# A change to a kernel

A Trainium2 kernel in raw Bass. Each change is traced through the code before it is run; then its result is given, and at the end why.

## The inputs

From the reference program:

~~~python
D_MODEL = 1024
BATCH = 1
SEQ = 256
DEPTH = 2
N_HEADS = 16
HEAD_DIM = D_MODEL // N_HEADS
N_MIXERS = 2
DILATED_GROUPS = ((128, 1), (512, 4), (2048, 16))
N_DIL_GROUPS = len(DILATED_GROUPS)
N_KV_HEADS = 4
Q_PER_KV = N_HEADS // N_KV_HEADS
Q_BLOCK = 128
GRID_W = 64
ROPE_THETA = 10000.0
D_FF = (7 * D_MODEL) // 2
N_EXPERTS = 8
TOP_K = 2
N_MOD = 6
EPS = 1e-6
NEG_INF = -1e30
kernel_name = 'hybrid_dilated_axial_moe_encoder'
_drawn_inputs = setup_inputs
def setup_inputs(seed: int = 0) -> dict:
    key = jax.random.key(seed)
    ks = jax.random.split(key, 18)
    f32 = jnp.float32
    D = D_MODEL
    def nrm(k, shape, fan_in):
        return jax.random.normal(k, shape, f32) * (fan_in ** -0.5)
    return {
        'x': jax.random.normal(ks[0], (BATCH, SEQ, D), f32),
        'c': jax.random.normal(ks[1], (BATCH, D), f32),
        'mod_w': nrm(ks[2], (DEPTH, D, N_MOD * D), D),
        'mod_b': 0.02 * jax.random.normal(ks[3], (DEPTH, N_MOD * D), f32),
        'norm_g': 1.0 + 0.02 * jax.random.normal(ks[4], (DEPTH, 4, D), f32),
        'l0_w_in': nrm(ks[5], (D, N_DIL_GROUPS * 3 * D), D),
        'l0_w_out': nrm(ks[6], (D, D), D),
        'l0_ffn_w_gate': nrm(ks[7], (D, D_FF), D),
        'l0_ffn_w_up': nrm(ks[8], (D, D_FF), D),
        'l0_ffn_w_down': nrm(ks[9], (D_FF, D), D_FF),
        'l1_w_in': nrm(ks[10], (D, D + 2 * N_KV_HEADS * HEAD_DIM), D),
        'l1_q_norm_g': 1.0 + 0.02 * jax.random.normal(ks[11], (HEAD_DIM,), f32),
        'l1_k_norm_g': 1.0 + 0.02 * jax.random.normal(ks[12], (HEAD_DIM,), f32),
        'l1_w_out': nrm(ks[13], (D, D), D),
        'l1_router_w': nrm(ks[14], (D, N_EXPERTS), D),
        'l1_exp_w_gate': nrm(ks[15], (N_EXPERTS, D, D_FF), D),
        'l1_exp_w_up': nrm(ks[16], (N_EXPERTS, D, D_FF), D),
        'l1_exp_w_down': nrm(ks[17], (N_EXPERTS, D_FF, D), D_FF),
    }
def setup_inputs(seed=0):
    import zlib
    import numpy as np
    out = dict(_drawn_inputs(seed))
    spreads = {}
    factors = {'l1_q_norm_g': 3.654, 'l1_k_norm_g': 3.653}
    for name, (base, spread) in spreads.items():
        noise = np.random.default_rng([zlib.crc32(name.encode()), seed]).standard_normal(out[name].shape)
        drawn = base * np.exp(spread * noise) if base else spread * noise
        out[name] = __import__('jax').numpy.asarray(drawn.astype(out[name].dtype))
    for name, factor in factors.items():
        out[name] = (out[name] * factor).astype(out[name].dtype)
    return out
~~~

## The kernel

This version passes the check below. Parts that the changes do not touch are left out, as marked.

~~~python
from contextlib import ExitStack
import numpy as np
import concourse.bass as bass
from concourse import mybir
F32 = mybir.dt.float32
F32R = mybir.dt.float32r
BF16 = mybir.dt.bfloat16
I32 = mybir.dt.int32
ALU = mybir.AluOpType
ACT = mybir.ActivationFunctionType
AX = mybir.AxisListType.X
DGE_RING = 3072
# ... lines 13 to 20 left out
P = 128
D = 1024
T = 256
NT = T // P
KC = D // P
NH = 16
DH = D // NH
NKV = 4
# ... lines 29 to 31 left out
FF = 3584
NE = 8
NEXTRA = 6
HP = P // 2
# ... lines 36 to 38 left out
BANK = 512
# ... lines 40 to 50 left out
NHALF = FF // 256
# ... lines 52 to 56 left out
NF = FF // 512
PASSES = ("S", "L", "S", "S", "S", "S", "M", "M")
ORDER = (7, 0, 3, 4, 5, 6, 1, 2)
FIRST_M = 6
SPILL = ((0, 64), (0, 192), (1, 192), (2, 64), (3, 64), (4, 64), (5, 64), (6, 128), (7, 128))
NS = len(SPILL)
LOOPS = NE + NEXTRA
def has_a(kind):
    return kind in "ML"
def has_b(kind):
    return kind in "SL"
def steps_a(q):
    return NF * sum(has_a(kind) for kind in (PASSES + ("M",))[:q])
WIDE = 1
def sequence():
    steps = [(0, i) for i in range(NF)]
    wide = 0
# ... lines 74 to 80 left out
SEQ = sequence()
def steps_b(q, i):
    return sum(has_b(PASSES[u]) for u, _ in SEQ[:SEQ.index((q, i))])
def wide_before(n):
    return sum(u == WIDE for u, _ in SEQ[:n])
def gathers(q):
    return sum(has_a(kind) + has_b(kind) for kind in (PASSES + ("M",))[:q])
# ... lines 88 to 90 left out
C_ID, C_ONE, C_UP, C_IOTA, C_DESC, C_EI, C_ORDER, C_SPILL = 0, 128, 256, 384, 512, 520, 528, 536
C_COS, C_SIN, C_DIST = 548, 676, 804
SEEN = T + 2 * P
NCONST = C_DIST + NT * SEEN
# ... lines 95 to 127 left out
def build(nc, dram, out):
    ctx = ExitStack()
    with ctx:
        def sb(name, shape, dt=F32):
            return ctx.enter_context(nc.sbuf_tensor(name, shape, dt))
        def sem(name):
            return ctx.enter_context(nc.semaphore(name))
# ... lines 135 to 142 left out
        ahi = sb("ahi", [P, KC, T], F32R)
        alo = sb("alo", [P, KC, T], F32R)
        gb = sb("gb", [P, D])
        cst = sb("cst", [P, NCONST])
# ... lines 147 to 150 left out
        acol = sb("acol", [P, 4, KC])
# ... lines 152 to 189 left out
        hhb = sb("hhb", [P, 4, P], F32R)
        xgb = arena[:, 12544:13056].rearrange("p (k t) -> p k t", k=KC)
# ... lines 192 to 195 left out
        xg = arena[:, 7168:8192].rearrange("p (k t) -> p k t", k=KC)
        Sel = arena[:, 8192:8448].rearrange("p (t s) -> p t s", t=NT)
        Sg = arena[:, 8448:8704].rearrange("p (t s) -> p t s", t=NT)
        SgT = arena[:, 8704:8960]
# ... lines 200 to 222 left out
        sel_x, part_x = scratch(430, NEXTRA * NS), scratch(490, 2 * NEXTRA * NS)
        base_x, first_x = scratch(600, NEXTRA), scratch(610, 2 * NEXTRA)
# ... lines 225 to 228 left out
        ps = ctx.enter_context(nc.psum_tensor("ps", [P, 8 * BANK], F32))
        def bank(b, a=0, z=BANK):
            return ps[:, b * BANK + a:b * BANK + z]
# ... lines 232 to 283 left out
        t_done = sem("t_done")
        hhi_done = sem("hhi_done")
# ... lines 286 to 297 left out
        selT = sem("selT")
        selT_e = sem("selT_e")
        gath = sem("gath")
        xg_done = sem("xg_done")
# ... lines 302 to 312 left out
        ghi_done = sem("ghi_done")
        glo_done = sem("glo_done")
# ... lines 315 to 317 left out
        def shift_of(k):
            return mcol[:, (k // 2) * 6 + (k % 2) * 3, :]
# ... lines 320 to 336 left out
        def waits(eng, s, value):
            if not isinstance(value, int) or value > 0:
                eng.wait_ge(s, value)
# ... lines 340 to 346 left out
        def _(sp):
            def fetch(s, rr, src, dims):
                waits(sp, lo_done, s - RAW + 1 + 6 * rr)
# ... lines 350 to 359 left out
            def first_vector(V):
                for kc in range(KC):
                    m = KC * V + kc
                    waits(sp, mod_used, m - FIRST + 1)
# ... lines 364 to 373 left out
            sp.dma_start(cst[:, C_DIST:NCONST], dram["consts"][:, C_DIST:NCONST]).then_inc(dist_landed, 16)
# ... lines 375 to 398 left out
            def e_down(e, i, s, rr):
                waits(sp, lo_done, s + 1 - RAW + 1 + 6 * rr)
# ... lines 401 to 454 left out
        def _(pool):
            def fetch_vector(layer, v):
                for kc in range(KC):
                    waits(pool, mod_used, 48 * layer + 8 * v + kc - MRAW + 1)
# ... lines 459 to 472 left out
        def _(act):
            def high(s, rr=0):
                act.wait_ge(landed[s % RAW], 16 * (s // RAW + 1) + 16 * rr)
                waits(act, hi_used, s - SPL + 1 + 6 * rr)
                waits(act, lo_done, s - SPL + 1 + 6 * rr)
                act.activation(whi[s % SPL][:, :], raw[s % RAW][:, :], ACT.Copy).then_inc(hi_done, 1)
            def squares(c, srcs, wait_for=None):
                act.activation(warm[:, :], ones[:, 0:1], ACT.Sqrt)
                for tt in range(NT):
# ... lines 482 to 486 left out
                    act.activation(rms[:, c, tt:tt + 1], ss[:, c, tt:tt + 1], ACT.Sqrt,
                                   bias=eps[:, 0:1]).then_inc(sqrt_done, 1)
            def modulated(k, split=True):
                act.wait_ge(acol_done, k + 1)
                for q in range(4):
                    if q < 2:
                        act.wait_ge(xT_done, 4 * k + q + 1)
                        for j in range(2):
                            kc = 2 * q + j
                            ins = act.activation(*in_order(k, kc, bank(turned_bank(k, q), j * T, j * T + T)), ACT.Identity,
                                                 bias=shift_of(k)[:, kc:kc + 1], scale=acol[:, k, kc:kc + 1])
                        ins.then_inc(ht_done, 1)
                    if split:
# ... lines 500 to 503 left out
                        act.activation(ahi[:, 2 * q:2 * q + 2, :], ht[:, 2 * q:2 * q + 2, :],
                                       ACT.Copy).then_inc(ahi_done, 1)
            def gate_row(k):
                act.wait_ge(gbp_done, k + 1)
                act.activation(gb[:, :], ps[:, 4 * BANK:6 * BANK], ACT.Copy).then_inc(gb_done, 1)
# ... lines 509 to 512 left out
            act.dma_start(cst[:, 0:C_DIST], dram["consts"][:, 0:C_DIST]).then_inc(vectors, 16)
# ... lines 514 to 530 left out
            def turned_high(q, pairs):
                act.wait_ge(o_done, pairs)
                act.activation(ahi[:, 2 * q:2 * q + 2, :], oT[:, 2 * q:2 * q + 2, :], ACT.Copy).then_inc(ahi_done, 1)
            def evacuate_qkv(s):
# ... lines 535 to 537 left out
                if n == 0:
                    waits(act, s_done, 4 * (quarter - 1))
# ... lines 540 to 542 left out
                else:
                    waits(act, pv_done, 4 * (quarter - 1))
                    ins = act.activation(V0[quarter % 2][:, :, g, :], src.rearrange("p (t c) -> p t c", t=NT), ACT.Copy)
                ins.then_inc(qkv_evac, 1)
            def exponentials(u):
                act.wait_ge(nm_done, u + 1)
                for r in range(2):
                    ins = act.activation(SB[u % 3][:, r, :], SB[u % 3][:, r, :], ACT.Exp,
                                         bias=nm[:, 2 * u + r:2 * u + r + 1],
                                         accum_out=den[:, 2 * u + r:2 * u + r + 1])
                ins.then_inc(e_done, 1)
            def copy_turned(u):
                act.wait_ge(pt_done, u + 1)
                act.activation(PT[:, u % 2, :, :].rearrange("p r k -> p (r k)"), ps[:, 4 * BANK:6 * BANK],
                               ACT.Copy).then_inc(pte_a, 1)
            def copy_output(pair):
                act.wait_ge(pv_done, 2 * pair + 2)
                act.activation(oT[:, pair, :], bank(6, pair % 2 * T, pair % 2 * T + T), ACT.Copy).then_inc(o_done, 1)
# ... lines 561 to 606 left out
            def silu(f, used):
                act.wait_ge(w_used, used)
                waits(act, h_ready, f)
                act.activation(sgl, bank(4), ACT.Silu).then_inc(silu_done, 1)
            def hidden_high(f):
                act.wait_ge(t_done, f + 1 - NHALF)
                act.activation(hhi[:, :], bank(6), ACT.Copy).then_inc(hhi_done, 1)
            def dense_high(f, used):
                act.wait_ge(h_ready, f + 1)
                act.wait_ge(w_used, used)
                act.activation(hhi[:, :], hsb, ACT.Copy).then_inc(hhi_done, 1)
# ... lines 618 to 636 left out
            for k in range(N_IN1):
# ... lines 638 to 642 left out
                act.activation(qkv[:, :, k * 256:k * 256 + 256], bank(k % 2).rearrange("p (t c) -> p t c", t=NT),
                               ACT.Copy).then_inc(in1_evac, 1)
# ... lines 645 to 656 left out
            for t in range(20):
                if t < 16:
                    u = t
                    act.wait_ge(nm_done, 16 + u + 1)
                    for r in range(2):
                        ins = act.activation(P1[:, u % 3, r * T:r * T + T], bank(2 * (u % 2) + r, 0, T), ACT.Exp,
                                             bias=nm[:, 2 * u + r:2 * u + r + 1],
# ... lines 664 to 667 left out
                if t >= 5 and t % 2:
                    i = (t - 5) // 2
                    act.wait_ge(pv_done, 16 + 2 * i + 2)
                    act.activation(oT[:, i, :], bank(6 + i % 2, 0, T), ACT.Copy).then_inc(o_done, 1)
# ... lines 672 to 677 left out
            def evacuate_gather(dst, hi, n, b, unit, earlier):
                act.wait_ge(gath, unit)
                waits(act, glo_done, earlier)
                for kc in range(KC):
                    ins = act.activation(dst[:, kc, :], ps[:, b * BANK + kc * n:b * BANK + (kc + 1) * n], ACT.Identity,
                                         bias=shift_of(3)[:, kc:kc + 1], scale=acol[:, 3, kc:kc + 1])
                ins.then_inc(xg_done, 1)
# ... lines 685 to 690 stand in the diff
                unit = gathers(q) + p
                if has_a(PASSES[q]):
                    unit = unit + 1
                    same = q == FIRST_M + 1
                    evacuate_gather(xg, None if same else ahi[:, :, 0:P], P, b, unit, unit - 1)
# ... lines 696 to 702 stand in the diff
                    act.wait_ge(w_used, s)
                    act.activation(ye, ps[:, 0:2 * BANK], ACT.Copy).then_inc(ye_done, 1)
                if before is not None and has_b(PASSES[before[0]]):
                    n = steps_b(*before) + 1
                    act.wait_ge(tb_done, n)
                    act.activation(sb_s, bank(7, 0, 4 * HP), ACT.Silu).then_inc(sb_silu, 1)
                    act.wait_ge(hb_done, n)
                    act.activation(hhb[:, :, 0:HP], sb_h, ACT.Copy).then_inc(bhi_done, 1)
                if has_a(kind):
                    silu(NHALF + steps_a(q) + i + rr, s + 2 + 6 * rr)
                high(s + 1 + SPL, rr)
                if has_b(kind):
                    act.wait_ge(w_used, s + 2)
                    act.activation(sb_g, bank(2), ACT.Copy).then_inc(gb_copied, 1)
                if early:
                    early()
                if before is not None and has_a(PASSES[before[0]]):
                    hidden_high(NHALF + steps_a(before[0]) + before[1] + rr)
                high(s + 2 + SPL, rr)
                if has_b(kind):
                    act.wait_ge(w_used, s + 4)
# ... lines 724 to 731 stand in the diff
            def expert_pass(q, p=0, final=False):
                rr = NF * p
                aside = {}
                if not final:
                    aside[5] = lambda: evacuate_gathers(q + 1, 2, p)
                    aside[6] = lambda: high_again(p, tile_of(q, 6), rr)
                for i in range(1, NF):
                    step(q, i, (q, i - 1), rr, 5 if final and i == NF - 1 else 6, aside.get(i))
                if final:
                    hidden_high(NHALF + steps_a(q) + NF - 1 + rr)
                    gate_row(3)
                    act.wait_ge(w_used, tile_of(q + 1, 0) + 2 + 6 * rr)
                else:
                    step(q + 1, 0, (q, NF - 1), rr)
                    act.wait_ge(w_used, tile_of(q + 1, 1) + 6 * rr)
                act.activation(ye, ps[:, 0:2 * BANK], ACT.Copy).then_inc(ye_done, 1)
# ... lines 748 to 762 stand in the diff
            loops = act.value_load(ids[0:1, LOOPS:LOOPS + 1], min_val=1, max_val=NEXTRA + 1)
            with act.Fori(0, loops) as p:
                expert_pass(FIRST_M, p)
            expert_pass(FIRST_M, loops, True)
            squares(7, [yacc[:, tt, :] for tt in range(NT)],
                    [(y_add, 4 * (FIRST_M + loops) - 1), (y_add, 4 * (FIRST_M + loops) + 1)])
            for c in (1, 3):
                store(act, c)
        @block.tensor
        def _(pe):
# ... lines 773 to 816 left out
            def column_sums(V, b=7):
                pe.wait_ge(mod_used, 8 * V + 8)
                waits(pe, mcol_done, V)
# ... lines 820 to 868 left out
            def scores(u):
# ... lines 870 to 872 left out
                waits(pe, sb_done, 2 * u)
# ... lines 874 to 881 left out
            def turn(u):
                pe.wait_ge(pn_done, u + 1)
                waits(pe, pte_a, u)
# ... lines 885 to 888 left out
            def values(u):
                quarter, pair, tt = u // 4, u // 2, u % 2
                pe.wait_ge(pte_a, u + 1)
                if tt == 0:
                    waits(pe, o_done, pair - 1)
# ... lines 894 to 901 left out
            for quarter in range(NQ):
                u = 4 * (quarter - 1)
                for k in range(N_QKV):
                    s = N_QKV * quarter + k
                    waits(pe, qkv_evac, s - 1)
# ... lines 907 to 952 left out
            def down_tile(f, s, rr, last=False):
                pe.wait_ge(hlo_done, f + 1)
                ready(s, rr)
                for tt in range(NT):
                    for n in range(2):
                        for k in range(2):
                            fc = 2 * k + tt
# ... lines 960 to 980 left out
            pe.wait_ge(h_ready, NHALF)
# ... lines 982 to 1065 left out
            def gather_block(sel, n, b):
# ... lines 1067 to 1069 left out
                                        sel[:, tt, :], start=(tt == 0), stop=(tt == 1))
                ins.then_inc(gath, 1)
            def gather(q, b, p=0):
                pe.wait_ge(sel_done, q + 1 + p)
                if has_a(PASSES[q]):
                    gather_block(Sel, P, b)
                    b += 2
                if has_b(PASSES[q]):
# ... lines 1078 to 1086 stand in the diff
                for dst, stat, a, stop in low:
                    ins = pe.matmul(dst, stat, wlo[s % SPL][:, a:a + BANK], start=False, stop=stop, skip_group_check=True)
                ins.then_inc(w_used, 1)
            def half_bank(b):
                return ps[0:HP, b * BANK:(b + 1) * BANK]
            def expert_tiles(q, ba, bb, s, rr, between=None):
                for k in range(2):
                    if k and between:
                        between()
                    high, low = [], []
                    for kk in range(4):
                        kc, a = 4 * k + kk, kk * BANK
                        first, last = kc == 0, kc == KC - 1
# ... lines 1100 to 1106 left out
            def folded_T(n):
                pe.wait_ge(ub_copied, n)
                waits(pe, hb_done, n - 1)
                for at, half in ((0, sb_g), (4 * HP, sb_u)):
                    for fc in range(4):
                        ins = pe.matmul(bank(7, at + fc * HP, at + fc * HP + HP), half[:, fc * P:fc * P + P], fold,
                                        start=True, stop=True)
                ins.then_inc(tb_done, 1)
            def downs(q, i, s, rr, after=None):
                wide = q == WIDE
                if has_a(PASSES[q]):
# ... lines 1118 to 1128 stand in the diff
                            first, last = (i == 0 or wide) and fc == 0, (i == NF - 1 or wide) and fc == 3
                            if has_a(PASSES[q]):
                                y = bank((4 if wide else 0) + n)
                                h_hi, h_lo = hhi[:, fc * P:fc * P + P], hlo[:, fc * P:fc * P + P]
                                high += [(y, h_hi, a, first), (y, h_lo, a, False)]
# ... lines 1134 to 1142 stand in the diff
                from_q = [(SgT, ye)]
                if q == FIRST_M - 1:
                    from_q += [(SgTl[:, 0:2 * P], yea), (SgTl[:, 2 * P:4 * P], yeb)]
                if tt and after_first:
                    pe.wait_ge(y_add, 4 * (q - 2 + p) + 3)
                for n in range(2):
                    for k, (gates, y) in enumerate(from_q):
# ... lines 1150 to 1152 left out
            def turn_gates(q, b, p=0):
                pe.wait_ge(sg_done, q + 1 + p)
                at = 0
                for here, gates in ((has_a(PASSES[q]), Sg), (has_b(PASSES[q]), Sgb)):
                    for tt in range(NT if here else 0):
                        ins = pe.transpose(bank(b, at, at + P), gates[:, tt, :], ident)
                        at += P
                ins.then_inc(selT, 1)
            def step(q, i, before, p=0, middle=None, n=0):
                s, kind, rr = tile_of(q, i), PASSES[q], NF * p
                fold_before = None
                if before is not None and has_b(PASSES[before[0]]):
                    pe.wait_ge(gb_copied, steps_b(*before) + 1)
                    fold_before = lambda: folded_T(steps_b(*before) + 1)
                if i == 0:
                    pe.wait_ge(glo_done, gathers(q + 1) + p)
                if has_a(kind):
                    pe.wait_ge(silu_done, NHALF + steps_a(q) + i + rr)
                added = 4 * wide_before(n - 1) if n else 0
                waits(pe, yb_add, added - 3)
                if q == WIDE:
                    waits(pe, yb_add, added)
                    pe.wait_ge(y_add, 1 + 4 * ((i + 1) // 2))
                expert_tiles(q, 4, 2, s, rr, fold_before)
                if before is not None and has_a(PASSES[before[0]]):
                    hidden_T(NHALF + steps_a(before[0]) + before[1] + rr)
                if middle:
                    waits(pe, yb_add, added)
                    middle()
                waits(pe, yb_add, added - 2)
                expert_tiles(q, 5, 3, s + 2, rr)
                if before is None:
                    return
                if before[1] == 0 and before[0] != WIDE:
# ... lines 1187 to 1207 stand in the diff
                    if i == 4:
                        return lambda: turn_gates(q, 7, p)
                    return (lambda: gather_next(q, p)) if i == 5 and not final else None
                if i == 5:
                    return lambda: (turn_gates(q, 6), gather_next(q) if q == FIRST_M - 1 else None)
                return None
            def expert_pass(q, p=0, final=False):
# ... lines 1215 to 1233 left out
            pe.wait_ge(y_add, 4 * (FIRST_M - 1 + loops) + 1)
# ... lines 1235 to 1238 left out
        def _(dve):
            def low(s, rr=0):
                dve.wait_ge(hi_done, s + 1 + 6 * rr)
                waits(dve, w_used, s - SPL + 1 + 6 * rr)
                dve.tensor_tensor(wlo[s % SPL][:, :], raw[s % RAW][:, :], whi[s % SPL][:, :].bitcast(F32),
                                  ALU.subtract).then_inc(lo_done, 1)
            def mod_tile(V, kc):
# ... lines 1246 to 1253 left out
                if kc == 0:
                    waits(dve, colsum, V)
                    dve.tensor_scalar(acc[:, :], src, c, None, ALU.mult).then_inc(mod_used, 1)
                else:
                    dve.wait_ge(mod_used, 8 * V + kc)
                    dve.scalar_tensor_tensor(acc[:, :], src, c, acc[:, :], ALU.mult, ALU.add).then_inc(mod_used, 1)
# ... lines 1260 to 1267 left out
            def modulation(k):
                dve.wait_ge(mcol_done, k // 2 * 6 + k % 2 * 3 + 2)
                dve.scalar_tensor_tensor(acol[:, k, :], scale_of(k), 1.0, norm_of(k, 0), ALU.add,
                                         ALU.mult).then_inc(acol_done, 1)
            def normalise(c, n):
                for tt in range(NT):
                    root(c, tt)
                    dve.tensor_scalar(xo[:, tt, :], xs[:, tt, :], rstd[:, c, tt:tt + 1], None,
                                      ALU.mult).then_inc(xn_done, 1)
# ... lines 1277 to 1285 left out
            def low_stationary(k):
                for q in range(4):
                    dve.wait_ge(ahi_done, 4 * k + q + 1)
                    dve.tensor_tensor(alo[:, 2 * q:2 * q + 2, :], ht[:, 2 * q:2 * q + 2, :],
                                      ahi[:, 2 * q:2 * q + 2, :].bitcast(F32), ALU.subtract).then_inc(alo_done, 1)
            def diagonals(sub):
                dve.wait_ge(mcol_done, sub // 2 * 6 + sub % 2 * 3 + 3)
                dve.tensor_tensor(gcol[:, sub, :], gate_of(sub), norm_of(sub, 1), ALU.mult).then_inc(gcol_done, 1)
# ... lines 1294 to 1297 left out
            def residual(c, sub, ys):
# ... lines 1299 to 1301 left out
                for tt in range(NT):
                    root(c, tt)
                    dve.scalar_tensor_tensor(xo[:, tt, :], ys[tt], rstd[:, c, tt:tt + 1], gb[:, :], ALU.mult,
                                             ALU.mult).then_inc(post_t, 1)
# ... lines 1306 to 1330 left out
            def turned_low(k, q):
                dve.wait_ge(ahi_done, 4 * k + q + 1)
                dve.tensor_tensor(alo[:, 2 * q:2 * q + 2, :], oT[:, 2 * q:2 * q + 2, :],
                                  ahi[:, 2 * q:2 * q + 2, :].bitcast(F32), ALU.subtract).then_inc(alo_done, 1)
            def distances(u):
                quarter, jp, tt = u // 4, u % 4 // 2, u % 2
                dve.wait_ge(s_done, u + 1)
                waits(dve, pt_done, u - 2)
                at = C_DIST + tt * SEEN
                for r in range(2):
                    dve.scalar_tensor_tensor(SB[u % 3][:, r, :], cst[:, at:at + SEEN], -slope(4 * quarter + 2 * jp + r),
                                             bank(2 + r), ALU.mult, ALU.add).then_inc(sb_done, 1)
# ... lines 1343 to 1394 left out
            def hidden(f, used):
                dve.wait_ge(silu_done, f + 1)
                dve.wait_ge(w_used, used)
                dve.tensor_tensor(hsb, sgl, bank(5), ALU.mult).then_inc(h_ready, 1)
            def hidden_low(f, src):
                dve.wait_ge(hhi_done, f + 1)
                dve.tensor_tensor(hlo[:, :], src, hhi[:, :].bitcast(F32), ALU.subtract).then_inc(hlo_done, 1)
# ... lines 1402 to 1431 left out
            step = [0]
            def chain(ins):
                step[0] += 1
                ins.then_inc(rope, 1)
                dve.wait_ge(rope, step[0])
# ... lines 1437 to 1445 left out
            for k in range(N_IN1):
# ... lines 1447 to 1453 left out
                if k < 5:
# ... lines 1455 to 1465 left out
                    if n == 0:
                        dst = t1[:, :, k * 256:k * 256 + 256].rearrange("p t (h d) -> p t h d", d=DH)
                        chain(dve.tensor_tensor(dst, qk, t2[:, 1], ALU.add))
                    else:
                        dst = t1[:, :, D:D + 2 * NKV * DH].rearrange("p t (h c d) -> p t h c d", h=NKV, c=2)
# ... lines 1471 to 1504 left out
            def routing(ins):
                made[0] += 1
                ins.then_inc(route, 1)
                dve.wait_ge(route, made[0])
# ... lines 1509 to 1538 left out
            dve.tensor_tensor(fold, ident[:, 0:HP], ident[:, HP:P], ALU.add).then_inc(fold_done, 1)
# ... lines 1540 to 1547 left out
            def routing_gates():
                dve.wait_ge(e_gate, 1)
                routing(dve.tensor_scalar(per_tile(R_G2), per_tile(R_E), 1.0, None, ALU.add))
                routing(dve.reciprocal(per_tile(R_G1), per_tile(R_G2)))
                routing(dve.tensor_tensor(per_tile(R_G2), per_tile(R_E), per_tile(R_G1), ALU.mult))
                routing(dve.tensor_tensor(r3("gate"), r3("oh1"), spread(per_tile(R_G1)), ALU.mult))
                routing(dve.tensor_tensor(r3("gt2"), r3("oh2"), spread(per_tile(R_G2)), ALU.mult))
                routing(dve.tensor_tensor(r3("gate"), r3("gate"), r3("gt2"), ALU.add))
            def routing_order():
                routing(dve.scalar_tensor_tensor(key, bank(5, 0, NE), float(NE), desc, ALU.mult, ALU.add))
                routing(dve.memset(key[:, 0:1], -1.0))
                routing(dve.tensor_tensor(square(above), by_place(key),
                                          key.unsqueeze(2).broadcast_to([P, NE, NE]), ALU.is_gt))
                routing(dve.tensor_reduce(place, square(above), AX, ALU.add))
                routing(dve.tensor_tensor(square(chosen), by_place(place),
                                          order.unsqueeze(2).broadcast_to([P, NE, NE]), ALU.is_equal))
# ... lines 1564 to 1569 stand in the diff
                p4 = part.rearrange("p (t a e) -> p t a e", t=NT, a=NE)
                for name, dst in (("rank", slot_q), ("gate", gate_q)):
                    routing(dve.tensor_tensor(p4, square(chosen).unsqueeze(1).broadcast_to([P, NT, NE, NE]),
                                              r3(name).unsqueeze(2).broadcast_to([P, NT, NE, NE]), ALU.mult))
                    routing(dve.tensor_reduce(tiled(dst), p4, AX, ALU.add))
                routing(dve.tensor_scalar(tail_q, tiled(slot_q)[:, :, 1], -float(P), None, ALU.add))
            def with_first(dst, src):
                routing(dve.tensor_copy(dst[..., 1:NS], src))
                routing(dve.tensor_copy(dst[..., 0:1], src[..., 0:1]))
            def routing_spill():
                with_first(count_x, count_q)
# ... lines 1581 to 1586 stand in the diff
                    routing(dve.tensor_copy(b, a))
                    routing(dve.tensor_tensor(b[:, d:NS], a[:, d:NS], a[:, 0:NS - d], ALU.add))
# ... lines 1589 to 1599 stand in the diff
                                          .broadcast_to([P, NEXTRA, NS]), ALU.is_equal))
                routing(dve.tensor_tensor(s3, s3, over(flag_x), ALU.mult))
# ... lines 1602 to 1608 stand in the diff
                    routing(dve.tensor_tensor(h4, s3.unsqueeze(1).broadcast_to([P, NT, NEXTRA, NS]),
                                              tiled(src).unsqueeze(2).broadcast_to([P, NT, NEXTRA, NS]), ALU.mult))
                    routing(dve.tensor_reduce(f3, h4, AX, ALU.add))
                    if n == 0:
                        routing(dve.tensor_tensor(f3, f3, base_x.unsqueeze(1).broadcast_to([P, NT, NEXTRA]),
                                                  ALU.subtract))
                    routing(dve.tensor_copy(tab[:, 2:2 + NEXTRA, 2 * n:2 * n + 2].rearrange("p x t -> p t x"), f3))
# ... lines 1616 to 1624 left out
            def gathered_low(q, p=0):
                unit = gathers(q) + p
                if has_a(PASSES[q]):
                    unit = unit + 1
                    dve.wait_ge(ghi_done, unit)
                    dve.tensor_tensor(alo[:, :, 0:P], xg, ahi[:, :, 0:P].bitcast(F32), ALU.subtract).then_inc(glo_done, 1)
                if has_b(PASSES[q]):
                    unit = unit + 1
                    tail = (alo if q == WIDE else ahi)[:, :, P:2 * P]
                    dve.wait_ge(ghi_done, unit)
                    dve.tensor_tensor(tail[:, :, HP:P], xgb, tail[:, :, 0:HP].bitcast(F32),
                                      ALU.subtract).then_inc(glo_done, 1)
# ... lines 1637 to 1657 left out
            def choose_gates(q):
                if q == WIDE:
                    whole_gates(at_place(slot_q, q), at_place(gate_q, q))
                    half_gates(tails, at_place(gate_q, q)).then_inc(sg_done, 1)
                else:
                    half_gates(at_place(slot_q, q), at_place(gate_q, q)).then_inc(sg_done, 1)
            def choose_slots(q):
                if q == WIDE:
                    whole_slots(at_place(slot_q, q))
                    half_slots(tails).then_inc(sel_done, 1)
                elif q == FIRST_M:
                    whole_slots(at_place(slot_q, q)).then_inc(sel_done, 1)
                else:
                    dve.wait_ge(gath, gathers(q))
                    half_slots(at_place(slot_q, q)).then_inc(sel_done, 1)
            def choose(p, final=False):
                dve.tensor_copy(cur[:, :], tab[:, bass.ds(p, 2), :].rearrange("p a c -> p (a c)")).then_inc(cur_done, 1)
                dve.wait_ge(cur_done, p + 1)
                whole_gates([cur[:, tt:tt + 1] for tt in range(NT)],
                            [cur[:, 2 + tt:3 + tt] for tt in range(NT)]).then_inc(sg_done, 1)
                if not final:
                    whole_slots([cur[:, 4 + tt:5 + tt] for tt in range(NT)]).then_inc(sel_done, 1)
            def turned_gates(q, p=0):
                dve.wait_ge(selT, q + 1 + p)
                if q == WIDE:
                    dve.tensor_copy(SgTl, bank(6)).then_inc(selT_e, 1)
                else:
                    dve.tensor_copy(SgT, bank(7 if PASSES[q] == "M" else 6, 0, NT * P)).then_inc(selT_e, 1)
            def step(q, i, before, p=0, tiles=6, aside=None, post=None):
                s, kind, rr = tile_of(q, i), PASSES[q], NF * p
                if before is not None and has_b(PASSES[before[0]]):
                    n = steps_b(*before) + 1
                    dve.wait_ge(sb_silu, n)
                    waits(dve, blo_done, n - 1)
                    dve.tensor_tensor(sb_h.rearrange("p f t -> p (f t)"), sb_s, bank(7, 4 * HP, 8 * HP),
                                      ALU.mult).then_inc(hb_done, 1)
                low(s + SPL, rr)
                if before is not None and has_b(PASSES[before[0]]):
# ... lines 1696 to 1703 stand in the diff
                    aside()
                if has_a(kind):
                    hidden(NHALF + steps_a(q) + i + rr, s + 4 + 6 * rr)
                if post:
                    post()
                for j in range(3, tiles):
                    if j == 5 and before is not None and before[0] == WIDE:
                        dve.wait_ge(w_used, s + 6)
                        for b, total in ((2, yeb), (4, yea)):
                            for n in range(2):
                                at = 4 * before[1] + (b - 2) + n
                                part_y = total[:, n * BANK:n * BANK + BANK]
                                if before[1]:
                                    dve.wait_ge(yb_add, at - 3)
                                    ins = dve.tensor_tensor(part_y, part_y, bank(b + n), ALU.add)
                                else:
                                    ins = dve.tensor_copy(part_y, bank(b + n))
                                ins.then_inc(yb_add, 1)
                    low(s + j + SPL, rr)
            def expert_pass(q, p=0, final=False):
                aside = {2: lambda: add_scattered(q, 0, 2, p),
                         3: lambda: (add_scattered(q, 1, 2, p), choose(p, final)),
                         4: lambda: turned_gates(q, p)}
                for i in range(1, NF):
                    post = (lambda: gathered_low(q + 1, p)) if i == 6 and not final else None
                    step(q, i, (q, i - 1), p, 5 if final and i == NF - 1 else 6, aside.get(i), post)
                if final:
                    hidden_low(NHALF + steps_a(q) + NF - 1 + NF * p, bank(6))
# ... lines 1732 to 1747 stand in the diff
                    return asides[q, i]
                if q in (0, WIDE, FIRST_M):
                    return None
                return {2: lambda: add_scattered(q, 0, 4),
                        3: lambda: (add_scattered(q, 1, 4), choose_gates(q), choose_slots(q + 1)),
                        5: lambda: turned_gates(q)}.get(i)
            gathered_low(0)
# ... lines 1755 to 1781 left out
~~~

## The check

Each version is built for the chip and then run in the instruction-level simulator with its race detector on. The run must end, and the outputs must be finite and agree with the reference within bounds. A version can fail by a data race, a semaphore race, a deadlock, NaN or inf, wrong values, a read of memory that it has not written, or a refusal by the build. The simulator fills memory that was never written with NaN and refuses most reads of bytes that still belong to an earlier tile. The race detector takes semaphore waits and drains, with what follows from them, as order. Queue order serves between TensorE's matmuls and transposes, except in the row-tile case below; on another engine it does not order a compute instruction's write after an earlier compute instruction's read, whatever the distance. It also counts as data races, when nothing orders them, two engines on one PSUM bank and 32-partition quadrant, reads included; two matmuls from different row tiles of one tiling mode into one bank and quadrant; and two Pool instructions in which different Q7 cores both read or both write the same 16 partitions, the cores being counted from each operand's start partition. A wait on an engine's compute instruction covers its earlier compute instructions. Most reads of SBUF or PSUM bytes last written under another tensor's name are refused, padding included.

## Change 1, to the kernel above

~~~diff
--- before.py
+++ after.py
@@ -685,6 +685,21 @@
                 act.wait_ge(xg_done, unit)
                 if hi is not None:
                     act.activation(hi, dst, ACT.Copy).then_inc(ghi_done, 1)
+            def gathered_part(q, b, kcs):
+                unit = gathers(q) + 1
+                if kcs[0] == 0:
+                    act.wait_ge(gath, unit)
+                    waits(act, glo_done, unit - 1)
+                for kc in kcs:
+                    ins = act.activation(xg[:, kc, :], ps[:, b * BANK + kc * P:b * BANK + (kc + 1) * P], ACT.Identity,
+                                         bias=shift_of(3)[:, kc:kc + 1], scale=acol[:, 3, kc:kc + 1])
+                if kcs[-1] == KC - 1:
+                    ins.then_inc(xg_done, 1)
+            def gathered_high(q):
+                act.wait_ge(xg_done, gathers(q) + 1)
+                act.activation(ahi[:, :, 0:P], xg, ACT.Copy).then_inc(ghi_done, 1)
+            def gathered_tail():
+                evacuate_gather(xgb, tail_of(WIDE), HP, 6, gathers(WIDE) + 2, gathers(WIDE))
             def tail_of(q):
                 return (alo if q == WIDE else ahi)[:, :, P:P + HP]
             def evacuate_gathers(q, b, p=0):
@@ -696,7 +711,7 @@
                 if has_b(PASSES[q]):
                     both = has_a(PASSES[q])
                     evacuate_gather(xgb, tail_of(q), HP, b + 2 * both, unit + 1, unit - both)
-            def step(q, i, before, rr=0, tiles=6, aside=None, early=None, left=None):
+            def step(q, i, before, rr=0, tiles=6, aside=None, early=None, left=None, gathered=None):
                 s, kind = tile_of(q, i), PASSES[q]
                 high(s + SPL, rr)
                 if left is not None:
@@ -724,8 +739,14 @@
                     act.activation(sb_u, bank(3), ACT.Copy).then_inc(ub_copied, 1)
                 if aside:
                     aside()
+                if gathered is not None:
+                    gathered_part(gathered, 4, range(0, KC // 2))
                 for j in range(3, tiles):
                     high(s + j + SPL, rr)
+                    if gathered is not None and j == 3:
+                        gathered_part(gathered, 4, range(KC // 2, KC))
+                    if gathered is not None and j == 4:
+                        gathered_high(gathered)
             def high_again(p, s, rr):
                 act.wait_ge(w_used, s + 4 + 6 * rr)
                 act.activation(ahi[:, :, 0:P], xg, ACT.Copy).then_inc(ghi_done, 1)
@@ -748,15 +769,17 @@
             evacuate_gathers(0, 4)
             act.activation(warm[:, :], ones[:, 0:1], ACT.Silu)
             for n, (q, i) in enumerate(SEQ):
-                aside, early = None, None
+                early, gathered = None, None
                 if i == 5 and q == 0:
-                    aside = lambda: evacuate_gathers(WIDE, 4)
+                    gathered = WIDE
+                elif i == 6 and q == 0:
+                    early = gathered_tail
                 elif i % 2 == 0 and q == WIDE:
                     early = lambda: evacuate_gathers(WIDE + 1 + i // 2, 6)
                 elif i == 5 and q == FIRST_M - 1:
-                    aside = lambda: evacuate_gathers(FIRST_M, 4)
+                    gathered = FIRST_M
                 left = SEQ[n - 2] if n >= 2 and SEQ[n - 2][1] == NF - 1 and SEQ[n - 2][0] != WIDE else None
-                step(q, i, SEQ[n - 1] if n else None, 0, 6 if n else 4, aside, early, left)
+                step(q, i, SEQ[n - 1] if n else None, 0, 6 if n else 4, None, early, left, gathered)
             act.wait_ge(w_used, tile_of(FIRST_M, 1))
             act.activation(ye, ps[:, 0:2 * BANK], ACT.Copy).then_inc(ye_done, 1)
             act.wait_ge(routed, 2)
@@ -1078,9 +1101,11 @@
                     gather_block(Selb, HP, b)
             def tail_of(q):
                 return (alo if q == WIDE else ahi)[:, :, P:2 * P]
-            def tile_products(s, rr, high, low):
+            def tile_products(s, rr, high, low, before_tail=None):
                 pe.wait_ge(hi_done, s + 1 + 6 * rr)
-                for dst, stat, a, start in high:
+                for n, (dst, stat, a, start) in enumerate(high):
+                    if before_tail is not None and n == 8:
+                        before_tail()
                     ins = pe.matmul(dst, stat, whi[s % SPL][:, a:a + BANK], start=start, stop=False, skip_group_check=True)
                 ins.then_inc(hi_used, 1)
                 ready(s, rr)
@@ -1118,11 +1143,11 @@
                     pe.wait_ge(hlo_done, NHALF + steps_a(q) + i + rr + 1)
                 if has_b(PASSES[q]):
                     pe.wait_ge(blo_done, steps_b(q, i) + 1)
-                if wide:
+                def tail_banks():
                     pe.wait_ge(gb_copied, steps_b(*after) + 1)
                     pe.wait_ge(ub_copied, steps_b(*after) + 1)
                 for k in range(2):
-                    high, low = [], []
+                    high, low, tail_high, tail_low = [], [], [], []
                     for n in range(2):
                         for kk in range(2):
                             fc, a = 2 * k + kk, kk * D + n * BANK
@@ -1134,9 +1159,9 @@
                                 low += [(y, h_hi, a, last)]
                             if has_b(PASSES[q]):
                                 b = (2 if wide else 0) + n
-                                high += [(bank(b), hhb[:, fc, :], a, first)]
-                                low += [(half_bank(b), hhb[:, fc, 0:HP], a, last)]
-                    tile_products(s + k, rr, high, low)
+                                tail_high += [(bank(b), hhb[:, fc, :], a, first)]
+                                tail_low += [(half_bank(b), hhb[:, fc, 0:HP], a, last)]
+                    tile_products(s + k, rr, high + tail_high, low + tail_low, tail_banks if wide and k == 0 else None)
             def scatter(q, tt, b, p=0, after_first=True):
                 pe.wait_ge(ye_done, q - 1 + p)
                 pe.wait_ge(selT_e, q + p)
@@ -1187,21 +1212,22 @@
                     waits(pe, ye_done, before[0] - 1 + p)
                 downs(before[0], before[1], s + 4, rr, (q, i))
             def gather_next(q, p=0):
-                if q == 0:
-                    pe.wait_ge(selT_e, 1)
-                else:
+                if q:
                     pe.wait_ge(y_add, 4 * (q - 1 + p) + 1)
                 gather(q + 1, 2 if PASSES[q] == "M" else 4, p)
             def gather_after(i):
-                pe.wait_ge(selT_e, WIDE + 1 + i // 2 if i else 1)
+                if i:
+                    pe.wait_ge(selT_e, WIDE + 1 + i // 2)
+                else:
+                    pe.wait_ge(xg_done, gathers(WIDE + 1))
                 gather(WIDE + 1 + i // 2, 6)
             def middle_of(q, i, p=0, final=False):
                 if q == 0:
-                    return {4: lambda: turn_gates(0, 6), 5: lambda: gather_next(0)}.get(i)
+                    return (lambda: gather_next(0)) if i == 5 else None
                 if q == WIDE:
                     return (lambda: gather_after(i)) if i % 2 == 0 else None
-                if (q, i) == (WIDE + 1, 1):
-                    return lambda: turn_gates(WIDE, 6)
+                if q == WIDE + 1 and i < 2:
+                    return lambda: turn_gates(i, 6)
                 if i in (2, 3):
                     return lambda: scatter(q, i - 2, 2 if PASSES[q] == "M" else 4, p)
                 if PASSES[q] == "M":
@@ -1564,6 +1590,7 @@
                 routing(dve.tensor_tensor(square(part[:, 0:64]), square(chosen), by_place(experts), ALU.mult))
                 routing(dve.tensor_reduce(idf[:, 0:NE], square(part[:, 0:64]), AX, ALU.add))
                 dve.tensor_copy(ids[0:1, 0:NE], idf[0:1, 0:NE]).then_inc(routed, 1)
+            def routing_counts():
                 routing(dve.tensor_tensor(square(part[:, 0:64]), square(chosen), by_place(bank(5, 0, NE)), ALU.mult))
                 routing(dve.tensor_reduce(count_q, square(part[:, 0:64]), AX, ALU.add))
             def routing_places():
@@ -1581,6 +1608,7 @@
                 with_first(id_x, idf[:, 0:NE])
                 with_first(tiled(slot_x), tiled(slot_q))
                 with_first(tiled(gate_x), tiled(gate_q))
+            def routing_before():
                 routing(dve.tensor_tensor(flag_x, count_x, cst[:, C_SPILL:C_SPILL + NS], ALU.is_gt))
                 a, b = flag_x, sum_x
                 for d in (1, 2, 4, 8):
@@ -1589,11 +1617,11 @@
                     a, b = b, (other_x if b is sum_x else sum_x)
                 routing(dve.tensor_scalar(idf[:, LOOPS:LOOPS + 1], a[:, NS - 1:NS], 1.0, None, ALU.add))
                 routing(dve.tensor_tensor(before_x, a, flag_x, ALU.subtract))
+            s3 = sel_x.rearrange("p (x c) -> p x c", x=NEXTRA)
+            h3 = part_x[:, 0:NEXTRA * NS].rearrange("p (x c) -> p x c", x=NEXTRA)
+            h4 = part_x.rearrange("p (t x c) -> p t x c", t=NT, x=NEXTRA)
+            f3 = first_x.rearrange("p (t x) -> p t x", t=NT)
             def routing_extra():
-                s3 = sel_x.rearrange("p (x c) -> p x c", x=NEXTRA)
-                h3 = part_x[:, 0:NEXTRA * NS].rearrange("p (x c) -> p x c", x=NEXTRA)
-                h4 = part_x.rearrange("p (t x c) -> p t x c", t=NT, x=NEXTRA)
-                f3 = first_x.rearrange("p (t x) -> p t x", t=NT)
                 def over(v):
                     return v.unsqueeze(1).broadcast_to([P, NEXTRA, NS])
                 routing(dve.tensor_tensor(s3, over(before_x), experts[:, 0:NEXTRA].unsqueeze(2)
@@ -1602,7 +1630,9 @@
                 routing(dve.tensor_tensor(h3, s3, over(id_x), ALU.mult))
                 routing(dve.tensor_reduce(idf[:, NE:NE + NEXTRA], h3, AX, ALU.add))
                 dve.tensor_copy(ids[0:1, NE:LOOPS + 1], idf[0:1, NE:LOOPS + 1]).then_inc(routed, 1)
-                routing(dve.tensor_tensor(h3, s3, over(cst[:, C_SPILL:C_SPILL + NS]), ALU.mult))
+            def routing_table():
+                routing(dve.tensor_tensor(h3, s3, cst[:, C_SPILL:C_SPILL + NS].unsqueeze(1)
+                                          .broadcast_to([P, NEXTRA, NS]), ALU.mult))
                 routing(dve.tensor_reduce(base_x, h3, AX, ALU.add))
                 routing(dve.memset(tab[:, :, :], -1.0))
                 for n, (src, q) in enumerate(((slot_x, slot_q), (gate_x, gate_q))):
@@ -1696,8 +1726,10 @@
                     dve.wait_ge(bhi_done, n)
                     dve.tensor_tensor(hhb[:, :, HP:P], sb_h, hhb[:, :, 0:HP].bitcast(F32), ALU.subtract)\
                         .then_inc(blo_done, 1)
+                if before is not None and before[0] == WIDE:
+                    hidden_low(NHALF + steps_a(WIDE) + before[1], bank(6))
                 low(s + 1 + SPL, rr)
-                if before is not None and has_a(PASSES[before[0]]):
+                if before is not None and has_a(PASSES[before[0]]) and before[0] != WIDE:
                     hidden_low(NHALF + steps_a(before[0]) + before[1] + rr, bank(6))
                 low(s + 2 + SPL, rr)
                 if aside:
@@ -1732,16 +1764,19 @@
                 else:
                     step(q + 1, 0, (q, NF - 1), p)
             asides = {
-                (0, 1): lambda: (routing_order(), routing_gates()),
-                (0, 2): routing_places,
-                (0, 3): lambda: (choose_gates(0), choose_slots(WIDE)),
-                (0, 4): lambda: turned_gates(0),
+                (0, 1): routing_order,
+                (0, 2): lambda: (routing_counts(), routing_gates()),
+                (0, 3): routing_places,
+                (0, 4): lambda: (choose_gates(0), choose_slots(WIDE)),
                 (0, 5): lambda: diagonals(3),
                 (0, 6): lambda: (gathered_low(WIDE), choose_slots(WIDE + 1)),
                 **{(WIDE, 2 * k): lambda k=k: gathered_low(WIDE + 1 + k) for k in range(4)},
-                (WIDE + 1, 0): lambda: choose_gates(WIDE),
-                (WIDE + 1, 1): lambda: (turned_gates(WIDE), routing_spill()),
-                (WIDE + 1, 4): routing_extra,
+                (WIDE + 1, 0): lambda: (turned_gates(0), choose_gates(WIDE)),
+                (WIDE + 1, 1): lambda: turned_gates(WIDE),
+                (WIDE + 2, 1): routing_spill,
+                (WIDE + 2, 4): routing_before,
+                (WIDE + 3, 1): routing_extra,
+                (WIDE + 3, 4): routing_table,
             }
             def aside_of(q, i):
                 if (q, i) in asides:
~~~

### Trace

1. The hunks, in diff order:
 - ACT adds `gathered_part`, `gathered_high` and `gathered_tail`: banks 4 and 5 to `xg`, bank 6 to `xgb`; semaphores gath, glo_done, xg_done, ghi_done.
 - ACT `step` gains `gathered`, and splits the evacuation around `high(s+3)` and `high(s+4)`.
 - The ACT main loop uses these at (0,5), (0,6) and (5,5).
 - PE `tile_products` gains `before_tail`; `downs` splits its list into A products and tail products.
 - PE `gather_next(0)` drops its selT_e wait; `gather_after(0)` now waits xg_done; `turn_gates(0, 6)` moves from step (0,4) to step (2,0).
 - The DVE routing functions are split; `s3`, `h3`, `h4`, `f3` move out one scope.
 - DVE `hidden_low` after a WIDE step moves before `low(s + 1 + SPL)`.
 - The DVE `asides` table is rescheduled; `turned_gates(0)` moves to (2,0).

2. Numbers. PASSES[0]="S" gives gathers(1)=1. PASSES[1]="L" gives gathers(2)=3, and gathers(3)=4. steps_a(1)=0, so the hidden index of (1,0) is 14.

3. Split gather at (0,5). PE `gather(1, 4)` fills banks 4 and 5 (8 x 128 columns), then bank 6 (8 x 64). ACT waits gath 2, then glo_done 1, and reads chunks 0-3 from bank 4 and 4-7 from bank 5; chunk 7 increments xg_done to 2. `gathered_high` waits 2, and ghi_done follows. At (0,6), `gathered_tail` passes unit 3 and earlier 1, the same pair as the old `unit + 1, unit - both`. DVE `gathered_low(WIDE)` at (0,6) waits ghi_done 2 and 3, and both come. Could PE overwrite banks 4 and 5 early? Pass 0 is kind S, with products in banks 2 and 3; (1,0) waits `glo_done, gathers(q + 1)` = 3. Closed.

4. Bank 6 at (0,5) without selT_e 1. That wait guarded the DVE copy of the turned gates, which are no longer in bank 6 then. At (1,0), `gather_after(0)` waits xg_done 3, which is the tail's evacuation. Closed.

5. Bank 5 counts. `routing_counts` at (0,2) reads bank 5 one step later than before. The gather that rewrites it waits `sel_done, q + 1 + p` = 2, incremented by `choose_slots(WIDE)` at (0,4), later on DVE. That wait covers the earlier instructions. Closed.

6. `downs` for WIDE. Per k the A part of `high` holds 2 x 2 x 2 = 8 entries, so index 8 is the first tail product. `if before_tail is not None and n == 8` calls `tail_banks` just before the first write of bank 2 or 3; k=1 follows on PE. The start flags travel with their entries. Closed.

7. What lies around (2,0)? Lines 74 to 80 of `sequence` are left out, but printed waits fix the place. SEQ starts with the seven steps of pass 0. (1,0) gathers pass 2, and (2,0) waits `glo_done` 4, which DVE makes in its (WIDE,0) aside; so (1,0) comes before (2,0). (1,1) waits `y_add, 1 + 4 * ((i + 1) // 2)` = 5, and `add_scattered` of pass 2 runs at (2,2) and (2,3); so (1,1) comes after these. Hence SEQ[7]=(1,0), SEQ[8]=(2,0), and `before` at (2,0) is (1,0).

8. PE step (2,0), in issue order after the first `expert_tiles`:
 - `has_a(PASSES[before[0]])` holds for L, so `hidden_T(14)` runs. Its body is left out, but ACT consumes it with `act.wait_ge(t_done, f + 1 - NHALF)` then `act.activation(hhi[:, :], bank(6), ACT.Copy)`. DVE subtracts from `bank(6)` too. So its 512 columns are in bank 6.
 - Then `if middle: waits(pe, yb_add, added); middle()`. n=8, `wide_before(7)` counts SEQ[:7], all pass 0, so added is 0 and `waits` emits nothing.
 - `middle_of(2, 0)` is now `turn_gates(0, 6)`. It waits sg_done 1 and writes two 128-column transposes into bank 6, columns 0 to 255.

9. Does anything hold these transposes until `hidden_high` and `hidden_low` have read bank 6? sg_done 1 comes from `choose_gates(0)` at (0,4), four steps earlier on DVE, so it says nothing of f=14. The ACT copy waits t_done 1, which orders it after `hidden_T` only, not before later PE instructions. The wait that does depend on the readers is `pe.wait_ge(hlo_done, NHALF + steps_a(q) + i + rr + 1)` in `downs`, issued after `middle()` and after the second `expert_tiles`. Could an unseen tail of `hidden_T` wait for its own consumer? Nothing printed suggests it, and its other calls rely on that later hlo_done wait.

10. Consequence. PE writes bank 6 on all four quadrants while ACT reads the whole bank, and DVE reads it after hhi_done. Two engines touch the same bytes with no order. The Trainium skill's PSUM page says that TensorE write against ScalarE read on one bank and quadrant is a collision that the hardware does not arbitrate. Columns 0 to 255 of the transposed hidden can also be replaced by gates, so values would be wrong as well. Before the change the earliest such transpose with pass 2 was at (2,1), whose `before` is (2,0), kind S with no `hidden_T`; `downs` in (2,0) had already waited hlo_done 15.

11. `turn_gates(1, 6)` at (2,1). It waits sg_done 2, from `choose_gates(WIDE)`, which follows `turned_gates(0)` on DVE in the (2,0) aside. The bank 6 copy of gates 0 is ordered, so this place is sound.

12. DVE `hidden_low` earlier at (2,0). It waits hhi_done, which ACT issues after `high(s+1+SPL)` and the copy of bank 2. That `high` waits for products of tile s+1 and its low part, which PE and DVE can finish without `low(s + 1 + SPL)`. No cycle appears.

13. Later routing. `routing_spill`, `routing_before`, `routing_extra` and `routing_table` keep their order, and `routed` 2 is awaited only after the SEQ loop. `before_x` precedes its use, and `s3` names the same scratch bytes. No fault follows.

14. Weighing: nothing before (2,0) blocks or races on the printed lines. The unordered bank 6 write at (2,0) exists on every schedule, because no semaphore lies between. Wrong values would only be its consequence. The forecast is a data race on PSUM bank 6 between the gate transposes and the reads of the WIDE hidden tile.

Verdict before the run: it fails with a data race (chance of passing: 6 in 100).

### Result

The version failed with a data race.

~~~text
PsumBankConflict: PSUM bank conflict (core 0): Activation READ(ps) and the earlier PE WRITE(ps) both use PSUM bank 6, partitions 0-31, and nothing orders them: the earlier instruction is PE instruction #5401 and engine Activation is only synchronized with PE instructions through #5399.
Prior Instruction I-10094 :  PE Matmult out=[dt.float32@ps_set+3200:[[4096, 128], [1, 128]]] in=[dt.float32@cst_set:[[1828, 128], [1, 128]], dt.float32@arena_set+10368:[[13312, 128], [1, 128]]] start_tensor_calc=True stop_tensor_calc=True is_transpose=True tile_size=(128, 128) tile_position=(0, 0)  update:S[selT]++1
Current Instruction I-3225 : ACT Activation wait:S[t_done]>=1 out=[dt.float32r@hhi_set:[[512, 128], [1, 512]]] in=[dt.float32@ps_set+3072:[[4096, 128], [1, 512]], 0, 1, 0] func=ActivationFunctionType.Copy  update:S[hhi_done]++1
~~~

## Trying a fix

Step 9 found this: PE #5401, the `turn_gates(0, 6)` transpose at (2,0) with `selT`, writes bank 6 while ACT's `hidden_high(14)`, behind only `t_done` 1, reads it. The repair must make PE wait for the readers: `hlo_done` 15, which covers `hidden_low` and the ACT copy.

~~~diff
--- before.py
+++ after.py
@@ -1228,5 +1228,5 @@
                     return (lambda: gather_after(i)) if i % 2 == 0 else None
                 if q == WIDE + 1 and i < 2:
-                    return lambda: turn_gates(i, 6)
+                    return lambda: (pe.wait_ge(hlo_done, NHALF + steps_a(WIDE) + 1), turn_gates(i, 6))
                 if i in (2, 3):
                     return lambda: scatter(q, i - 2, 2 if PASSES[q] == "M" else 4, p)
~~~

At (2,0) the wait follows `hidden_T(14)` and the first two weight tiles. ACT needs only those and `tb_done`; DVE now runs `hidden_low` before `low(s + 1 + SPL)`, so `hlo_done` 15 should come without the second `expert_tiles`. At (2,1) the value is already reached. `sg_done` 2 still guards the second transposes. The remaining risk is a second fault in the rescheduled routing or scratch lines, parts of which are unseen. Chance of passing: 82 in 100.

The patched version passed the check.

The run confirms that the `hlo_done` 15 wait closes the race; the patched version was not run on a chip. This cures the fault, but the second `expert_tiles` of (2,0) is now also ordered after the bank 6 reads. "must make PE wait" is too strong: a free bank could serve. "needs only those and `tb_done`" is false: ACT also does `act.wait_ge(hb_done, n)`. The wait at (2,1) adds nothing.

## Why change 1 failed

The checker's PSUM rule decides: two engines on one bank and quadrant, reads included, need an order. The Trainium skill's PSUM page says the chip does not arbitrate such a pair: it raises `PSUM_COLLISION`, and readers mostly get wrong data.

Before the change, `turn_gates(0, 6)` stood at (0,4), with no hidden tile pending in bank 6, and the gather into that bank waited `selT_e, 1`.

The trace in hindsight. Steps 8 and 9 decided it, and both hold: the transposes follow `hidden_T(14)`, and no wait between them depends on the readers.

Step 7 inferred (2,0) after (1,0) from waits, since part of `sequence` and the body of `add_scattered` are left out. Steps 8 and 9 relied on the unseen body of `hidden_T`. The message bears both out for this pair. It does not name the clash with the DVE read in step 10; that one rests on the printed waits alone. The trace named no separate second fault, and the patched version showed none.

To carry over. When a write to a shared PSUM bank moves to another step, list what the new neighbouring instructions leave in that bank, and check that a wait that orders their readers first comes before the moved write, not only later in the same step.
